# A change to a kernel

A Trainium2 kernel in raw Bass. Each change is traced through the code before it is run; then its result is given, and at the end why.

## The inputs

From the reference program:

~~~python
D_MODEL = 1024
BATCH = 1
SEQ = 512
DEPTH = 1
CHUNK = 64
QBLK = 128
ATT_HEADS = 16
ATT_HEAD_DIM = 64
ATT_WIDTH = ATT_HEADS * ATT_HEAD_DIM
POOL_WINDOWS = (2, 4, 8, 16)
POOL_GROUPS = len(POOL_WINDOWS)
POOL_WIDTH = D_MODEL
POOL_GROUP_DIM = POOL_WIDTH // POOL_GROUPS
SSM_EXPAND = 2
SSM_INNER = SSM_EXPAND * D_MODEL
SSM_HEAD_DIM = 64
SSM_HEADS = SSM_INNER // SSM_HEAD_DIM
SSM_GROUPS = 4
SSM_HEADS_PER_GROUP = SSM_HEADS // SSM_GROUPS
SSM_STATE = 128
SSM_CONV = 4
SSM_CONV_DIM = SSM_INNER + 2 * SSM_GROUPS * SSM_STATE
N_BRANCHES = 3
N_EXPERTS = 16
N_EXPERT_GROUPS = 4
EXPERTS_PER_GROUP = N_EXPERTS // N_EXPERT_GROUPS
TOP_K = 2
EXPERT_DFF = 512
MOE_BLOCK = 256
DEEPNORM_ALPHA = (2 * DEPTH) ** 0.25
DEEPNORM_BETA = (8 * DEPTH) ** -0.25
LN_EPS = 1e-5
RMS_EPS = 1e-6
IN_SPLITS = (ATT_WIDTH, ATT_WIDTH, ATT_WIDTH, ATT_HEADS, POOL_WIDTH,
             SSM_INNER, SSM_CONV_DIM, SSM_HEADS, N_BRANCHES * D_MODEL)
IN_WIDTH = sum(IN_SPLITS)
DEPTH_2 = 2
def setup_inputs(seed=0):
    out = dict(first_inputs(seed))
    for name, value in second_inputs(seed + 1).items():
        if name != "x":
            out[name + "_2"] = value
    return out
def setup_inputs(seed=0):
    import zlib
    import numpy as np
    out = dict(_drawn_inputs(seed))
    spreads = {}
    factors = {'b_forget': 44.68,
     'pool_scale': 3.384,
     'conv_b': 8.0,
     'd_skip': 6.687,
     'ssm_norm_w': 3.836,
     'b_ada': 2.943,
     'ln_ffn_b': 2.697,
     'mla_q_norm_2': 8.0,
     'mla_kv_norm_2': 8.0,
     'ssm_log_dt_2': 61.976,
     'ssm_a_re_2': 64.0,
     'ssm_a_im_2': 55.736,
     'ssm_b_re_2': 64.0,
     'ssm_b_im_2': 64.0,
     'ssm_c_re_2': 64.0,
     'ssm_c_im_2': 64.0,
     'ssm_b_glu_2': 64.0,
     'mlp_b1_2': 8.0,
     'mlp_b2_2': 6.092,
     'mod_mix_b_2': 8.0,
     'mod_ffn_b_2': 5.072,
     'ln_mix_b_2': 3.735,
     'ln_ffn_b_2': 3.889}
    for name, (base, spread) in spreads.items():
        noise = np.random.default_rng([zlib.crc32(name.encode()), seed]).standard_normal(out[name].shape)
        drawn = base * np.exp(spread * noise) if base else spread * noise
        out[name] = __import__('jax').numpy.asarray(drawn.astype(out[name].dtype))
    for name, factor in factors.items():
        out[name] = (out[name] * factor).astype(out[name].dtype)
    return out
~~~

## The kernel

This version passes the check below. Parts that the changes do not touch are left out, as marked.

~~~python
from contextlib import ExitStack, contextmanager
import math
import concourse.bass as bass
from concourse import mybir
F32 = mybir.dt.float32
I32 = mybir.dt.int32
F32R = mybir.dt.float32r
ALU = mybir.AluOpType
ACT = mybir.ActivationFunctionType
AX = mybir.AxisListType
P = 128
D = 1024
KD = D // P
T = 512
TB = T // P
# ... lines 16 to 18 left out
HT = HALF // P
# ... lines 20 to 51 left out
K2 = DF2 // P
# ... lines 53 to 79 left out
class Steps:
    def __init__(self, eng, sem, base=0):
        self.eng, self.sem, self.base, self.n = eng, sem, base, 0
    def __call__(self, ins):
        ins.then_inc(self.sem, 1)
        self.n += 1
        self.eng.wait_ge(self.sem, self.base + self.n)
    def start(self, ins):
        ins.then_inc(self.sem, 1)
        self.n += 1
        return self.n
    def after(self, n):
        self.eng.wait_ge(self.sem, self.base + n)
class Kernel:
    def __init__(self, nc, stack, ins):
        self.nc, self.stack, self.ins = nc, stack, ins
# ... lines 96 to 107 left out
    def sb(self, name, shape, dt=F32, stack=None):
        row = 4 * math.prod(shape[1:])
        return (stack or self.stack).enter_context(self.nc.sbuf_tensor(name, shape, dt, align_bytes=ALIGN if row >= ALIGN else 32))
# ... lines 111 to 134 left out
    k.eps_ln = k.sb("eps_ln", [P, 1])
# ... lines 136 to 166 left out
        total, mean, var, rstd = (sb(n, [P, TB]) for n in ("total", "mean", "var", "rstd"))
# ... lines 168 to 370 left out
                dve.tensor_scalar(mean[:, b:b + 1], total[:, b:b + 1], -1.0 / D, None, ALU.mult).then_inc(s["mean_ready"], 1)
# ... lines 372 to 379 left out
                dve.tensor_scalar(xt[:, b, :], xt[:, b, :], mean[:, b:b + 1], rstd[:, b:b + 1], ALU.add, ALU.mult).then_inc(s["scaled"], 1)
# ... lines 381 to 397 left out
    for j, first in enumerate((Q0, K0, V0)):
# ... lines 399 to 401 left out
def columns(w, first, n=STRIP):
# ... lines 403 to 411 left out
        self.sources, self.first = [], {}
# ... lines 413 to 456 left out
    SEMS = ("raw_loaded0", "raw_loaded1", "raw_loaded2", "raw_loaded3", "high_done", "low_done", "half_used", "x_high", "x_low")
    PRIMED = ("low_done", "half_used")
    def __init__(self, k, s, sb, parts=None):
# ... lines 460 to 464 left out
    def load(self, sp, n, src, base=0):
# ... lines 466 to 496 left out
    def __init__(self, k, block, s, sb, w, x=None, then=None, x_parts=None, ahead=None, parts=None):
# ... lines 498 to 549 left out
        def turn(n):
            pe.wait_ge(s["probs_done"], base + n + 1)
            if n >= 2:
                pe.wait_ge(s["turned_copied"], base + n - 1)
            for kb in range(units[n][1] + 1):
                mm = pe.transpose(ps[:, 3 + n % 2, kb * P:(kb + 1) * P], p_tiles[:, n % 3, kb * P:(kb + 1) * P], k.ident[:])
            mm.then_inc(s["turned"], 1)
# ... lines 557 to 606 left out
        def copy_turned(n):
            b = units[n][1]
            act.wait_ge(s["turned"], base + n + 1)
            if n >= 2:
                act.wait_ge(s["weighed"], 1 + base + n - 1)
            act.activation(pt_tiles[:, n % 2, 0:(b + 1) * P], ps[:, 3 + n % 2, 0:(b + 1) * P], ACT.Copy).then_inc(s["turned_copied"], 1)
# ... lines 613 to 633 left out
        bias = sb("bias", [HEADS, 1])
# ... lines 635 to 731 left out
            def turn(i, b):
                if b == 0 and i > 0:
                    pe.wait_ge(s["turned_copied"], UNITS * i)
                    sum_mod(i - 1)
                for hh in range(2):
                    unit = UNITS * i + 2 * b + hh
                    pe.wait_ge(s["probs_done"], unit + 1)
                    if unit >= 2:
                        pe.wait_ge(s["turned_copied"], unit - 1)
                    for kb in range(b + 1):
                        mm = pe.transpose(ps[:, 4 + hh, kb * P:(kb + 1) * P], p_tiles[:, unit % 4, kb * P:(kb + 1) * P], k.ident[:])
                    mm.then_inc(s["turned"], 1)
# ... lines 744 to 838 left out
            def copy_turned(i, b):
                for hh in range(2):
                    unit, n = UNITS * i + 2 * b + hh, (b + 1) * P
                    act.wait_ge(s["turned"], unit + 1)
                    if unit >= 2:
                        act.wait_ge(s["weighed"], (unit - 2) // 2 + 1)
                    act.activation(pt_tiles[:, hh, 0:n], ps[:, 4 + hh, 0:n], ACT.Copy).then_inc(s["turned_copied"], 1)
# ... lines 846 to 979 left out
    tiles = [("conv", 0, c) for c in range(NC_SSM)]
# ... lines 981 to 1002 left out
    tiles = ssm_tiles()
# ... lines 1004 to 1019 left out
        flat = k.w[:].rearrange("p s n -> p (s n)")
# ... lines 1021 to 1032 left out
        room = plain[:, 0].rearrange("p v k n -> p (v k n)")
# ... lines 1034 to 1040 left out
        row = sb("row", [P, DEEP - 1, T])
        row = [row[:, h, :] for h in range(DEEP - 1)] + [flat[:, 3 * KD * STRIP - T:]]
# ... lines 1043 to 1521 left out
        src = columns(self.w[n % 2 * HK * P:(n % 2 + 1) * HK * P, :], (ADA_FIRST + n // 2) * STRIP)
# ... lines 1523 to 1570 left out
    last = branch == 2
    STRIP_AT = (1, 3, 4, 5, 6, 8, 9, 10)
    done = 2 if last else 0
# ... lines 1574 to 1583 left out
        tiles = lambda n: range(n % PER * HT, (n % PER + 1) * HT)
# ... lines 1585 to 1741 left out
        tiles = lambda n: range(n % PER * HT, (n % PER + 1) * HT)
# ... lines 1743 to 1846 left out
    norm_sems = [f"norm_{x}" for x in TokenNorm.SEMS]
# ... lines 1848 to 1877 left out
            def scaled(first, last):
                for c in range(first, last):
                    act.activation(k.x[:, c, :], k.x[:, c, :], ACT.Copy, scale=alpha).then_inc(s["x_scaled"], 1)
# ... lines 1881 to 1950 left out
        for first, col in ((0, shift + KD), (SHIFT, shift)):
# ... lines 1952 to 1958 left out
        sem = lambda n: k.stack.enter_context(k.nc.semaphore(n))
# ... lines 1960 to 1974 left out
        self.done = {at: i + 1 for i, at in enumerate(order)}
# ... lines 1976 to 2035 left out
        both_b, row_pair, room = sb("both_b", [P, 2, D]), m.xg[0:2, 1, :], sb("room", [P, 2, D])
        spare = m.xg[:, 0, :]
        onehot, place, turn = spare[:, 0:T].rearrange("p (b n) -> p b n", b=TB), spare[:, T:T + P], spare[:, T + P:T + 2 * P]
        above = spare[:, T + 2 * P:].rearrange("p (g n o) -> p g n o", g=TB * GR, n=EG)
        shift_b, scale_b = both_b[:, 0, :], both_b[:, 1, :]
        neg_bias, centre, mean, square, var, root = (sb(n, [P, w]) for n, w in
                                                     (("neg_bias", 1), ("centre", TB), ("mean", TB), ("square", TB), ("var", TB), ("root", TB)))
# ... lines 2043 to 2056 left out
        cnt, over, end, late = (sb(n, [P, NE]) for n in ("cnt", "over", "end", "late"))
# ... lines 2058 to 2230 left out
            def scaled(c):
                dve.tensor_tensor(k.x[:, c, :], k.x[:, c, :], rstd, ALU.mult).then_inc(s["scaled"], 1)
# ... lines 2233 to 2262 left out
            dve.scalar_tensor_tensor(out=var[:], in0=var[:], scalar=1.0 / D, in1=square[:], op0=ALU.mult, op1=ALU.subtract).then_inc(s["var_ready"], 1)
# ... lines 2264 to 2397 left out
            def turn(n):
                pe.wait_ge(m.x_loaded[n % 2], 16 * (n // 2 + n % 2))
                for c in range(KD):
                    mm = pe.transpose(ps[:, c // 4, c % 4 * P:(c % 4 + 1) * P], xg[:, n % 2, c * P:(c + 1) * P], k.ident[:])
                mm.then_inc(s["x_turned"], 1)
# ... lines 2403 to 2528 left out
            dve.tensor_tensor(t[:], ps[:, 2, :], sig[:], ALU.mult).then_inc(s["gated"], 1)
# ... lines 2530 to 2544 left out
                dve.tensor_tensor(t[:], ps[:, 2, :], sig[:], ALU.mult).then_inc(s["gated"], 1)
# ... lines 2546 to 2582 left out
        mean, var, root = (sb(n, [P, TB]) for n in ("mean", "var", "root"))
# ... lines 2584 to 2659 left out
        self.done = k.stack.enter_context(k.nc.semaphore("latent_loaded"))
# ... lines 2661 to 2663 left out
def latent_stage(k, loads, cq, ckv, k_pe, cos, sin):
    ps = k.ps
    half = ROPE // 2
    with k.stage("latent", "freq_ready", "pos_loaded", "h_ready", "pos_ready", "angle_done", "vec_step", "sin_done", "proj_done", "sq_done", "ms_done", "log_done",
# ... lines 2668 to 2673 left out
        root = sb("root", [P, 2, T])
        raw, swapped = sb("raw", [ROPE, T]), sb("swapped", [ROPE, T])
        NORMS = ((QL, 0, 2, "mla_q_norm_2"), (KVL, 2, 1, "mla_kv_norm_2"))
# ... lines 2677 to 2751 left out
def rotate(step, dve, out, src, raw, swapped, cos, sin, scale, last=None):
    half = ROPE // 2
# ... lines 2754 to 2776 left out
def latent_attention_stage(k, cq, ckv, k_pe, cos, sin, o_parts, ahead):
    ps = k.ps
    scale = 1.0 / math.sqrt(NOPE + ROPE)
    H = MLA_HEADS
    with k.stage("latent_attention", "w_loaded0", "w_loaded1", "qp_done", "qn_done", "kn_done", "v_done", "qn_copied", "kn_copied", "v_copied", "rope_step",
# ... lines 2782 to 2784 left out
        last = u.LAST
# ... lines 2786 to 2827 left out
            def turn(g):
                pe.wait_ge(s["probs_done"], g + 1)
                if g >= 2:
                    pe.wait_ge(s["turned_copied"], g - 1)
                for kb in range(g % TB + 1):
                    mm = pe.transpose(ps[:, 3 + g % 2, kb * P:(kb + 1) * P], u.p[:, g % 3, kb * P:(kb + 1) * P], k.ident[:])
                mm.then_inc(s["turned"], 1)
# ... lines 2835 to 2869 left out
        def _(act):
# ... lines 2871 to 2891 left out
            def copy_turned(g):
                n = u.width(g)
                act.wait_ge(s["turned"], g + 1)
                if g >= 2:
                    act.wait_ge(s["weighed"], g - 1)
                act.activation(u.pt[:, g % 2, 0:n], ps[:, 3 + g % 2, 0:n], ACT.Copy).then_inc(s["turned_copied"], 1)
# ... lines 2898 to 2915 left out
        def _(dve):
# ... lines 2917 to 2930 left out
            def normalise(g):
# ... lines 2932 to 2934 left out
                row = u.p[:, g % 3, 0:u.width(g)]
# ... lines 2936 to 2964 left out
H_SCALE, H_SHIFT, X_SCALE, X_SHIFT, N_SCALE, N_SHIFT, O_SCALE, O_SHIFT, ROOM = range(9)
class TokenNorm:
    SEMS = ("sum_ready", "shift_done", "shifted", "d_added", "squared", "q_added", "mean_done", "var_done", "spread", "var_ready", "log_done",
# ... lines 2968 to 2971 left out
        self.shift, self.mean, self.var = (k.ps[:, bank + j, :] for j in range(3))
# ... lines 2973 to 2981 left out
        pe.matmul(self.mean, ones, self.d_sum, start=True, stop=False)
        pe.wait_ge(s["q_added"], KD - 3)
        pe.matmul(self.var, ones, self.q_sum, start=True, stop=False)
# ... lines 2985 to 3001 left out
        act.activation(self.q_sum, self.mean, ACT.Square, scale=1.0 / D).then_inc(s["spread"], 1)
# ... lines 3003 to 3005 left out
        act.activation(self.rstd, self.rstd, ACT.Ln, bias=self.k.eps_ln[:]).then_inc(s["log_done"], 1)
        act.wait_ge(s["log_done"], 1)
        act.activation(self.rstd, self.rstd, ACT.Exp, scale=-0.5).then_inc(s["root_done"], 1)
# ... lines 3009 to 3020 left out
        before = self.x[:, 0, :] if c == 1 else self.d_sum
        dve.tensor_tensor(self.d_sum, before, self.x[:, c, :], ALU.add).then_inc(s["d_added"], 1)
    def dve_add_square(self, dve, c):
        s = self.s
        dve.wait_ge(s["squared"], c + 1)
        if c >= 2:
            dve.wait_ge(s["q_added"], c - 1)
        before = self.sq[:, 0, :] if c == 1 else self.q_sum
# ... lines 3029 to 3042 left out
    def dve_centre(self, dve, c):
# ... lines 3044 to 3046 left out
        dve.scalar_tensor_tensor(out=x, in0=self.mean, scalar=-1.0 / D, in1=x, op0=ALU.mult, op1=ALU.add).then_inc(s["centred"], 1)
    def dve_var(self, dve):
        s = self.s
        dve.wait_ge(s["var_done"], 1)
        dve.scalar_tensor_tensor(out=self.rstd, in0=self.var, scalar=1.0 / D, in1=self.q_sum, op0=ALU.mult,
                                 op1=ALU.subtract).then_inc(s["var_ready"], 1)
    def dve_scale(self, dve, c):
        s, x = self.s, self.x[:, c, :]
        if c == 0:
            dve.wait_ge(s["root_done"], 1)
# ... lines 3057 to 3091 stand in the diff
            odd, half = {PRODUCT_11: (0, 0), PRODUCT_21: (1, 0), PRODUCT_22: (1, 1)}[q]
            a = self.block(odd, half)[tiles]
        else:
            a = {PRODUCT_TWO: self.two, PRODUCT_THREE: self.three, PRODUCT_RIGHT: self.right, PRODUCT_FOUR: self.four}[q]
            a = a.rearrange("(s p) n -> s p n", p=P)[tiles]
        return a.rearrange("s p n -> p s n")
PRODUCT_11, PRODUCT_THREE, PRODUCT_RIGHT, PRODUCT_FOUR, PRODUCT_TWO, PRODUCT_22, PRODUCT_21 = range(7)
def tail_stage(k, layer, w_mix, x_parts, big, divided, ahead, beside, later):
    ps, w1, w2 = k.ps, k.ins["mlp_w1_2"][layer], k.ins["mlp_w2_2"][layer]
    mix, ffn = 48 + 24 * layer, 96 + 24 * layer
    STEPS, RES = 2, KD // HT
    HK = K2 // STEPS
    UP, GROUPS = HK // HT, KD // HT
    PER = UP + 2 * GROUPS
    N = RES + STEPS * PER
# ... lines 3107 to 3109 left out
    norm_sems = [f"{a}_{x}" for a in ("mix", "ffn") for x in TokenNorm.SEMS]
    with k.stage(name, "high_done", "low_done", "tile_done", "cols_step", "x_scaled", "evicted", "h_done", "x_high", "x_low", "x_ready",
                 "relu_done", "squared", "hidden_high", "hidden_low", "added", "next_high", "next_low",
                 *norm_sems, *S5Parameters.SEMS) as (block, s, sb):
# ... lines 3114 to 3188 left out
        def _(pe):
            def three(n, f, kk, x):
# ... lines 3191 to 3243 left out
        def _(act):
# ... lines 3245 to 3249 left out
            def affine(c, at, norm, parts_before):
# ... lines 3251 to 3253 left out
                act.activation(q[:, c % 2, :], k.x[:, c, :], ACT.Identity, scale=vec[:, at, c:c + 1],
                               bias=vec[:, at + 1, c:c + 1]).then_inc(s["h_done"], 1)
                act.wait_ge(s["h_done"], parts_before + c + 1)
                act.activation(h_parts[:, 0, c], q[:, c % 2, :], ACT.Copy).then_inc(s["x_high"], 1)
            def residual(c, at):
                act.activation(k.x[:, c, :], k.x[:, c, :], ACT.Identity, scale=vec[:, at, c:c + 1],
                               bias=vec[:, at + 1, c:c + 1]).then_inc(s["x_ready"], 1)
# ... lines 3261 to 3326 left out
        def _(dve):
# ... lines 3328 to 3360 left out
                    dve.tensor_tensor(q[:, c % 2, :], r[:, c % 2, :], r[:, c % 2, :], ALU.mult).then_inc(s["squared"], 1)
            def hidden_low(n):
# ... lines 3363 to 3365 left out
                    dve.tensor_tensor(hidden[:, 1, c], q[:, c % 2, :], hidden[:, 0, c].bitcast(F32), ALU.subtract).then_inc(s["hidden_low"], 1)
# ... lines 3367 to 3416 left out
def closing_stage(k, layer, w_mix, x_parts, big, divided, sums, out):
    ps, w1 = k.ps, k.ins["mlp_w1_2"][layer]
    mix, ffn = 48 + 24 * layer, 96 + 24 * layer
    RES, STEPS, UP, DOWN = KD // HT, 4, 4, 7
    N = RES + STEPS * (UP + DOWN)
# ... lines 3422 to 3424 left out
    PAIRS = STEPS * UP
    norm_sems = [f"mix_{x}" for x in TokenNorm.SEMS]
    FIRST, BEFORE, SECOND, BEHIND, LEFT, ALL, ACROSS, SIDE = range(8)
    STATIONARY = {PRODUCT_11: BEFORE, PRODUCT_THREE: ALL, PRODUCT_TWO: LEFT, PRODUCT_21: BEHIND, PRODUCT_22: ACROSS, PRODUCT_RIGHT: SIDE,
                  PRODUCT_FOUR: SECOND}
    BANK = {PRODUCT_11: 4, PRODUCT_THREE: 6, PRODUCT_RIGHT: 4, PRODUCT_FOUR: 2, PRODUCT_TWO: 6, PRODUCT_22: 4, PRODUCT_21: 0}
    KEPT = (PRODUCT_FOUR, PRODUCT_21)
    READ = [p for p in range(DOWN) if p not in KEPT]
    PER_STEP = 2 * len(READ)
    def reads(i, q, j):
# ... lines 3435 to 3441 stand in the diff
        q = e[:, 0:4].rearrange("p (c h) t -> p c (h t)", c=2)
# ... lines 3443 to 3449 stand in the diff
        b1 = k.places["mlp_b1_2"][0] + layer * K2
        gate_mix, gate_ffn = mix + 2 * KD, ffn + 2 * KD
        wide = k.h.rearrange("p c t -> p (c t)")
        gate, gain, shift = (wide[:, j * D:(j + 1) * D] for j in range(3))
        def z(t, half):
            return z_late[:, t - 2, half] if t >= 2 else k.big_plain[:, t, 14 + half, :]
        def z_row(t):
            return z_late[:, t - 2].rearrange("p h n -> p (h n)") if t >= 2 else k.big_plain[:, t, 14:16, :].rearrange("p h n -> p (h n)")
        def total(q, j):
            if q == PRODUCT_THREE:
                return sums_room[:, j, :]
            return z(*{PRODUCT_11: (2 + j, 0), PRODUCT_22: (2 + j, 1), PRODUCT_RIGHT: (j, 0), PRODUCT_TWO: (j, 1)}[q])
        def x_tile(t, half):
            return k.x[:, 4 * half:4 * half + 4, t * P:(t + 1) * P]
# ... lines 3464 to 3502 left out
        def _(sp):
            k.clear(sp)
            sp.dma_start(k.gate_row.rearrange("o (c p) -> p (o c)", p=P), k.mod[:, gate_ffn:gate_ffn + KD], allow_slow_non_contiguous=True).then_inc(s["gate_stored"], 16)
            for n in range(4, N):
                sp.wait_ge(s["tile_done"], tiles_to(n - 4))
                sp.dma_start(raw(n), source(n)).then_inc(k.raw_loaded[n % 4], 16)
                if n == N - DOWN + 3:
                    sp.wait_ge(s["gate_stored"], 16)
                    sp.dma_start(gate, k.gate_row.to_broadcast([P, D])).then_inc(s["gate_loaded"], 16)
                if n == N - DOWN + 4:
                    for dst, src in ((gain, k.ins["ln_ffn_g_2"][layer:layer + 1]), (shift, k.ins["ln_ffn_b_2"][layer:layer + 1])):
                        sp.dma_start(dst, src.to_broadcast([P, D])).then_inc(s["rows_loaded"], 16)
            for j in range(2):
                sp.wait_ge(s["row_ready"], j + 1)
                sp.dma_start(out[0, j * P:(j + 1) * P, :], z_row(j)).then_inc(s["stored"], 16)
            for j in range(2):
                sp.wait_ge(s["row_ready"], 2 + j + 1)
                sp.dma_start(out[0, (2 + j) * P:(3 + j) * P, :], z_row(2 + j)).then_inc(s["stored"], 16)
            sp.wait_ge(s["stored"], 16 * TB)
        @block.gpsimd
        def _(pool):
            step = Steps(pool, s["cols_step"])
# ... lines 3525 to 3529 left out
            step(pool.tensor_tensor(vec[:, H_SHIFT], vec[:, H_SHIFT], shift_f, ALU.add))
            step(pool.tensor_scalar(vec[:, X_SCALE], g1, ALPHA_2, None, ALU.mult))
# ... lines 3532 to 3537 stand in the diff
                for j, (w, v) in enumerate(((0, 0), (0, 1), (1, 0))):
                    mm = pe.matmul(ps[:, bank(n, f), :], w_part(n, w)[:, kk, f * P:(f + 1) * P], x[:, v, kk, :],
                                   start=(kk == 0 and j == 0), stop=(kk == KD - 1 and j == 2))
                return mm
            def products(n, x):
                for f in range(HT):
                    if n > SECOND_UP:
                        i, m = up(n)
                        if UP * i + m >= UP:
                            pe.wait_ge(s["relu_done"], HT * (UP * i + m - 1) + f + 1)
                        if i > 0 and m == 1:
                            pe.wait_ge(s["z_step"], reads(i - 1, PRODUCT_TWO, f))
                    for kk in range(KD):
                        mm = three(n, f, kk, x)
# ... lines 3552 to 3558 left out
            def room(i, q, j):
                if q == PRODUCT_11:
                    if i > 0:
                        pe.wait_ge(s["z_step"], reads(i - 1, PRODUCT_22, j))
                    if i == 1:
                        pe.wait_ge(s["x_copied"], 2 * TB)
                elif q == PRODUCT_THREE:
                    pe.wait_ge(s["relu_done"], HT * min(UP * (i + 1) + 1, PAIRS))
                elif q not in KEPT:
                    pe.wait_ge(s["z_step"], reads(i, {PRODUCT_RIGHT: PRODUCT_11, PRODUCT_TWO: PRODUCT_THREE, PRODUCT_22: PRODUCT_RIGHT}[q], j))
            def down_products(n):
                i, q = down(n)
                pe.wait_ge(s["relu_done"], HT * UP)
# ... lines 3572 to 3577 left out
            def first_two(n):
                i, q = down(n)
                for v in range(2):
                    pe.wait_ge(s["low_done"], n + v + 1)
                    for j in range(2):
                        room(i, q + v, j)
                        for kt in range(3):
                            pe.wait_ge(s["hidden_low"], UP * i + kt + 1)
                            down_three(n + v, i, q + v, j, kt)
                pe.wait_ge(s["hidden_low"], UP * i + 4)
# ... lines 3588 to 3590 left out
            def turn(g):
                t, half = g // 2, g % 2
                if g >= 2:
                    pe.wait_ge(s["x_copied"], g - 1)
                for c in range(4):
                    mm = pe.transpose(ps[:, 4 + g % 2, c * P:(c + 1) * P], k.x[:, 4 * half + c, t * P:(t + 1) * P], k.ident[:])
                mm.then_inc(s["x_turned"], 1)
# ... lines 3598 to 3606 left out
            for kk in range(KD):
                pe.wait_ge(s["x_low"], kk + 1)
                for n in (RES, SECOND_UP):
                    for f in range(HT):
                        mm = three(n, f, kk, h_parts)
                        if kk == KD - 1:
                            mm.then_inc(s["tile_done"], 1)
            for n in range(SECOND_UP + 1, N):
                pe.wait_ge(s["low_done"], n + 1)
# ... lines 3616 to 3627 stand in the diff
                    down_products(n)
        @block.scalar
        def _(act):
# ... lines 3631 to 3635 left out
            def affine(c, at, norm):
# ... lines 3637 to 3639 left out
                act.activation(q[:, c % 2, :], k.x[:, c, :], ACT.Identity, scale=vec[:, at, c:c + 1],
                               bias=vec[:, at + 1, c:c + 1]).then_inc(s["h_done"], 1)
                act.wait_ge(s["h_done"], c + 1)
                act.activation(h_parts[:, 0, c], q[:, c % 2, :], ACT.Copy).then_inc(s["x_high"], 1)
            def residual(c):
                act.activation(k.x[:, c, :], k.x[:, c, :], ACT.Identity, scale=vec[:, X_SCALE, c:c + 1],
                               bias=vec[:, X_SHIFT, c:c + 1]).then_inc(s["x_ready"], 1)
# ... lines 3647 to 3658 stand in the diff
            def copy_turned(g):
                t, half = g // 2, g % 2
                act.wait_ge(s["x_turned"], g + 1)
                act.activation(x_tile(t, half), ps[:, 4 + g % 2, :].rearrange("p (c n) -> p c n", n=P), ACT.Copy).then_inc(s["x_copied"], 1)
# ... lines 3663 to 3666 left out
            for c in range(KD):
                act.activation(k.x[:, c, :], k.x[:, c, :], ACT.Identity, scale=vec[:, O_SCALE, c:c + 1],
                               bias=vec[:, O_SHIFT, c:c + 1]).then_inc(s["x_scaled"], 1)
# ... lines 3670 to 3684 left out
            for n in range(RES, N):
# ... lines 3686 to 3689 left out
                if up(n):
                    i, m = up(n)
                    if i == 0 or m > 0:
                        hidden_high(UP * i + m)
                    if i == 0:
# ... lines 3695 to 3721 stand in the diff
                dve.tensor_tensor(w_part(n, 1), raw_half(k, n), w_part(n, 0).bitcast(F32), ALU.subtract).then_inc(s["low_done"], 1)
            def evict(c):
                dve.wait_ge(s["tile_done"], c + 1)
                dve.wait_ge(s["x_scaled"], c + 1)
                step(dve.scalar_tensor_tensor(out=k.x[:, c, :], in0=ps[:, c, :], scalar=k.mod[:, gate_mix + c:gate_mix + c + 1],
                                              in1=k.x[:, c, :], op0=ALU.mult, op1=ALU.add))
            def x_low(c):
# ... lines 3729 to 3740 stand in the diff
                comb(dve.tensor_tensor(e[:, ALL], e[:, LEFT], e[:, BEFORE], ALU.subtract))
                dve.tensor_tensor(e[:, ACROSS], e[:, ALL], e[:, BEHIND], ALU.add).then_inc(s["combined"], 1)
            def hidden_low(g):
                dve.wait_ge(s["hidden_high"], g + 1)
                dve.tensor_tensor(hidden_slice(g % UP, 1), e[:, 1:], hidden_slice(g % UP, 0).bitcast(F32), ALU.subtract).then_inc(s["hidden_low"], 1)
            def add(n):
                i, p = down(n)
                sums_step.after(sums_step.n)
                for j in range(2):
                    dve.wait_ge(s["tile_done"], HT * n + j + 1)
                    y = ps[:, BANK[p] + j, :]
                    if i == 0:
                        sums_step.start(dve.tensor_copy(total(p, j), y))
                    else:
                        sums_step.start(dve.tensor_tensor(total(p, j), total(p, j), y, ALU.add))
            def both(q):
                if q == PRODUCT_THREE:
                    return sums_room[:]
                late, half = {PRODUCT_11: (True, 0), PRODUCT_22: (True, 1), PRODUCT_RIGHT: (False, 0), PRODUCT_TWO: (False, 1)}[q]
                return z_late[:, :, half] if late else k.big_plain[:, 0:2, 14 + half, :]
            def join(dst, src, op):
# ... lines 3762 to 3776 stand in the diff
                end.after(end.n)
                dve.bn_aggr(agg[:, t, :], stats[:, t].rearrange("p h n -> p (h n)")).then_inc(s["mean_ready"], 1)
            def take(q, n):
                dve.wait_ge(s["tile_done"], tiles_to(n))
                at = BANK[down(n)[1]]
                joined(dve.tensor_tensor(both(q), both(q), ps[:, at:at + 2, :], ALU.add))
            def last_step(n):
                i, p = down(n)
                if p in READ[:3]:
                    add(n)
                    sums_step.after(sums_step.n)
                    if p == PRODUCT_11:
                        join(PRODUCT_THREE, PRODUCT_11, ALU.add)
                    elif p == PRODUCT_THREE:
                        join(PRODUCT_22, PRODUCT_THREE, ALU.subtract)
                    else:
# ... lines 3793 to 3821 stand in the diff
                        end(dve.tensor_tensor(r[:, j, :], ps[:, BANK[p] + j, :], gate_of(0), ALU.mult))
# ... lines 3823 to 3833 stand in the diff
            low(1)
            for n in range(RES):
# ... lines 3836 to 3855 left out
            for n in range(RES, N):
                if up(n):
                    i, m = up(n)
                    combine(UP * i + m)
                    if i == 0 or m > 0:
# ... lines 3861 to 3867 stand in the diff
                    i, p = down(n)
                    if i == STEPS - 1:
                        last_step(n)
# ... lines 3871 to 3874 left out
                    if p == DOWN - 1 and i + 1 < STEPS:
                        hidden_low(UP * (i + 1))
class S5Tables:
    def __init__(self, k, decay):
        room = k.big_plain.rearrange("p v c t -> p (v c t)")
# ... lines 3880 to 3883 left out
        self.turn = room[:, 3 * n:3 * n + 2 * S5_TILES * S5_CHUNKS].rearrange("p (r j t) -> p r j t", r=2, j=S5_TILES)
        self.decay = decay.rearrange("p (j t) -> p j t", j=S5_TILES)
        self.responses = k.nc.dram_tensor("s5_kernels", (P, 2 * S5_TILES * GC), F32, kind="Internal").ap()
S5_PART = 8
class S5Parameters:
    SEMS = ("dt_loaded", "b_loaded", "exp_done", "vec_step", "part_ready", "part_stored")
    TURNS = S5_TILES // S5_PART
    V_TILES = 4
    VS = S5_TILES // V_TILES
    PARTS = VS + TURNS
    def __init__(self, k, sb):
        J, C = S5_TILES, S5_CHUNK
# ... lines 3896 to 3901 left out
        self.room = sb("s5_room", [P, 2 * J * GC])
# ... lines 3903 to 3906 left out
        self.turn = self.room[:].rearrange("p (r j t) -> p r j t", r=2, j=S5_PART)
        self.v = self.room[:].rearrange("p (r j l c) -> p r j l c", r=2, j=self.V_TILES, l=C)
        self.lr, self.li = (k.cols[:, k.places[n][0]:k.places[n][0] + J] for n in ("ssm_a_re_2", "ssm_a_im_2"))
        self.turns_out = k.nc.dram_tensor("s5_rotations", (P, 2 * J * S5_CHUNKS), F32, kind="Internal").ap()
        self.v_out = k.nc.dram_tensor("s5_inputs", (P, 2 * J * C * GC), F32, kind="Internal").ap()
# ... lines 3912 to 3921 left out
    def store(self, sp, s, part):
        sp.wait_ge(s["part_ready"], part + 1)
        if part < self.VS:
            q, h = divmod(part, 2)
            dst = self.v_out.rearrange("p (q r h n) -> p q r h n", q=S5_TILES // S5_PART, r=2, h=2)[:, q, :, h]
        else:
            dst = self.turns_out.rearrange("p (r q n) -> p r q n", r=2, q=self.TURNS)[:, :, part - self.VS]
# ... lines 3929 to 3983 left out
    def spins(self):
        one = [self.rc, self.rs]
        for n in range(3):
            two = [self.spin[:, n, r, :] for r in range(2)]
            complex_product(self.step, self.dve, two, one, one, [P, S5_TILES], self.tmp)
            one = two
    def turn_first(self, part):
        step, dve, turn, mine = self.step, self.dve, self.turn, slice(part * S5_PART, (part + 1) * S5_PART)
# ... lines 3992 to 3998 left out
    def turn_double(self, n, last=False):
        J, turn, count = S5_PART, self.turn, n - 1 if last else n
# ... lines 4001 to 4008 left out
        self.turn_double(32, last=True)
# ... lines 4010 to 4043 left out
class S5Responses:
    SEMS = ("d_loaded", "zeroed", "vec_step", "c_turned", "c_copied", "x_out", "v_loaded")
    PART = S5_PART
    def __init__(self, k, par, room, sb):
        J = S5_TILES
# ... lines 4049 to 4054 left out
    def v(self, q):
        n = self.PART * S5_CHUNK * GC
        flat = (self.k.x[:], self.k.h)[q // 2].rearrange("p k t -> p (k t)")
# ... lines 4058 to 4068 left out
    def load_v(self, sp, half):
        dst = (self.k.x[:], self.k.h)[half].rearrange("p k t -> p (k t)")
# ... lines 4071 to 4081 left out
    def copy_c(self, act):
        k, s = self.k, self.s
        for r in range(2):
            act.wait_ge(s["c_turned"], r + 1)
            src = k.ps[:, 4 + r, :].rearrange("p (j c) -> p j c", c=GC)
            act.activation(self.c[:, r], src, ACT.Copy, scale=1.0 if r == 0 else -1.0).then_inc(s["c_copied"], 1)
        act.wait_ge(s["zeroed"], 1)
        for r in range(2):
            for g2, side in enumerate(S5_SIDES):
                src = k.ps[side, 4 + r, :].rearrange("p (j c) -> p j c", c=GC)
# ... lines 4092 to 4113 left out
def complex_product(step, dve, out, a, b, shape, room, sign=1):
    room = room[:, 0:math.prod(shape[1:])]
    if len(shape) > 2:
        names = "xyz"[:len(shape) - 1]
        room = room.rearrange(f"p ({' '.join(names)}) -> p {' '.join(names)}", **dict(zip(names, shape[1:])))
# ... lines 4119 to 4125 left out
def s5_stage(k, tab, par, resp, u, g, g_parts, parts, raw):
    ps = k.ps
    J, C, JQ = S5_TILES, S5_CHUNK, S5_PART
# ... lines 4129 to 4145 left out
        room = k.h.rearrange("p k t -> p (k t)")
# ... lines 4147 to 4423 left out
def glu_stage(k, g, g_parts, z_parts, ahead, parts):
    ps, w = k.ps, k.ins["ssm_w_glu_2"][0]
    N = D // HALF
# ... lines 4427 to 4478 left out
            def gated(n):
                for c in range(n * HT, (n + 1) * HT):
                    dve.wait_ge(s["sig_done"], c + 1)
                    if c >= 2:
                        dve.wait_ge(s["z_low"], c - 1)
                    dve.tensor_tensor(z[:, c % 2, :], g[:, c, :], sig[:, c % 2, :], ALU.mult).then_inc(s["gated"], 1)
                for c in range(n * HT, (n + 1) * HT):
                    dve.wait_ge(s["z_high"], c + 1)
                    dve.tensor_tensor(z_parts[:, 1, c], z[:, c % 2, :], z_parts[:, 0, c].bitcast(F32), ALU.subtract).then_inc(s["z_low"], 1)
# ... lines 4488 to 4666 left out
~~~

## The check

Each version is built for the chip and then run in the instruction-level simulator with its race detector on. The run must end, and the outputs must be finite and agree with the reference within bounds. A version can fail by a data race, a semaphore race, a deadlock, NaN or inf, wrong values, a read of memory that it has not written, or a refusal by the build. The simulator fills memory that was never written with NaN and refuses most reads of bytes that still belong to an earlier tile.

## Change 1, to the kernel above

~~~diff
--- before.py
+++ after.py
@@ -3057,35 +3057,29 @@
         dve.wait_ge(s["centred"], c + 1)
         dve.tensor_tensor(x, x, self.rstd, ALU.mult).then_inc(s["normed"], 1)
 class WeightSums:
-    SEMS = ("sum_two", "sum_three", "sum_right", "sum_four")
     def __init__(self, k, name, w):
         self.blocks = w.rearrange("(s two p) n -> two s p n", two=2, p=P)
-        self.sem = {x: k.stack.enter_context(k.nc.semaphore(x)) for x in self.SEMS}
+        self.formed = k.stack.enter_context(k.nc.semaphore("sums_formed"))
         rows = K2 // 2 * P
         self.two, self.three, self.right, self.four = (k.nc.dram_tensor(f"{name}_{x}", (rows, STRIP), F32, kind="Internal").ap()
                                                        for x in ("two", "three", "right", "four"))
     def block(self, odd, half):
         return self.blocks[odd][:, :, half * STRIP:(half + 1) * STRIP]
     def form(self, pool):
-        s = self.sem
-        view = lambda t: t.rearrange("(s p) n -> s p n", p=P)
-        two, three, right, four = (view(t) for t in (self.two, self.three, self.right, self.four))
-        pool.dma_start(two, self.block(0, 0)).then_inc(s["sum_two"], 16)
-        pool.dma_start(right, self.block(0, 1)).then_inc(s["sum_right"], 16)
-        pool.wait_ge(s["sum_two"], 16)
-        pool.dma_start(two, self.block(0, 1), accum_op=ALU.add).then_inc(s["sum_two"], 16)
-        pool.wait_ge(s["sum_right"], 16)
-        pool.dma_start(right, self.block(1, 1), accum_op=ALU.add).then_inc(s["sum_right"], 16)
-        pool.wait_ge(s["sum_two"], 32)
-        pool.dma_start(three, two).then_inc(s["sum_three"], 16)
-        pool.wait_ge(s["sum_three"], 16)
-        pool.dma_start(three, self.block(1, 1), accum_op=ALU.add).then_inc(s["sum_three"], 16)
-        pool.wait_ge(s["sum_three"], 32)
-        pool.dma_start(four, three).then_inc(s["sum_four"], 16)
-        pool.wait_ge(s["sum_four"], 16)
-        pool.dma_start(four, self.block(1, 0), accum_op=ALU.add).then_inc(s["sum_four"], 16)
-        pool.wait_ge(s["sum_right"], 32)
-        pool.wait_ge(s["sum_four"], 32)
+        n = 0
+        for i in range(K2 // KD):
+            tiles = slice(i * KD // 2, (i + 1) * KD // 2)
+            two, three, right, four = (t.rearrange("(s p) n -> s p n", p=P)[tiles] for t in (self.two, self.three, self.right, self.four))
+            for dst, src in ((two, self.block(0, 0)[tiles]), (right, self.block(0, 1)[tiles]), (three, None), (four, None)):
+                if src is None:
+                    src = two if dst is three else three
+                pool.dma_start(dst, src).then_inc(self.formed, 16)
+                n += 1
+                pool.wait_ge(self.formed, 16 * n)
+                last = self.block(*((0, 1) if dst is two else (1, 0) if dst is four else (1, 1)))[tiles]
+                pool.dma_start(dst, last, accum_op=ALU.add).then_inc(self.formed, 16)
+                n += 1
+                pool.wait_ge(self.formed, 16 * n)
     def source(self, i, q):
         tiles = slice(i * KD // 2, (i + 1) * KD // 2)
         if q in (PRODUCT_11, PRODUCT_21, PRODUCT_22):
@@ -3435,7 +3429,7 @@
         return PER_STEP * i + 2 * READ.index(q) + j + 1
     with k.stage("closing", "high_done", "low_done", "tile_done", "cols_step", "x_scaled", "evicted", "h_done", "x_high", "x_low", "x_ready",
                  "relu_done", "squared", "comb_step", "combined", "hidden_high", "hidden_low", "z_step", "x_turned", "x_copied", "gate_stored",
-                 "gate_loaded", "rows_loaded", "joined", "mean_ready", "log_done", "root_done", "last_step", "row_ready", "stored", *norm_sems) as (block, s, sb):
+                 "gate_loaded", "rows_loaded", "joined", "scaled", "x_late", "x_early", "early_summed", "mean_done", "var_ready", "mean_ready", "log_done", "root_done", "last_step", "row_ready", "stored", *norm_sems) as (block, s, sb):
         parts = divided
         h_parts = k.hp2
         r, e = sb("r", [P, 2, T]), sb("e", [P, 8, HTOK])
@@ -3443,7 +3437,7 @@
         sums_room = sb("sums", [P, 2, T])
         z_late = sb("z_late", [P, 2, 2, STRIP])
         stats, agg = sb("stats", [P, TB, 2, 6]), sb("agg", [P, TB, 2])
-        root = sb("root", [P, TB])
+        root, nmean, var = sb("root", [P, TB]), sb("nmean", [P, 2]), sb("var", [P, 2])
         vec = k.vec
         mix_norm = TokenNorm(k, s, "mix", 0, r, sums_room[:, 0, :], sums_room[:, 1, :])
         loads = [k.raw_base[slot] for slot in range(4)]
@@ -3532,6 +3526,13 @@
             step(pool.tensor_tensor(vec[:, ROOM], b2, gate_f, ALU.mult))
             step(pool.tensor_scalar(vec[:, X_SHIFT], sh1, ALPHA_2, None, ALU.mult))
             step(pool.tensor_tensor(vec[:, X_SHIFT], vec[:, X_SHIFT], vec[:, ROOM], ALU.add))
+            pool.wait_ge(s["x_copied"], 2 * TB)
+            for first, done, ready in ((2, "x_late", 2), (0, "x_early", 4)):
+                pool.wait_ge(s["scaled"], ready)
+                for t in (first, first + 1):
+                    pool.dma_start(z(t, 0).rearrange("p (c n) -> p c n", n=P), x_tile(t, 0), accum_op=ALU.add).then_inc(s[done], 16)
+            for done in ("x_late", "x_early"):
+                pool.wait_ge(s[done], 32)
         @block.tensor
         def _(pe):
             def three(n, f, kk, x):
@@ -3616,12 +3617,12 @@
                 if up(n):
                     products(n, h_parts)
                     g = UP * up(n)[0] + up(n)[1] - UP - 1
-                    if 0 <= g < TB:
+                    if 0 <= g < 2:
                         if g == 0:
                             pe.wait_ge(s["x_ready"], KD)
                             pe.wait_ge(s["z_step"], PER_STEP)
-                        turn(2 * g)
-                        turn(2 * g + 1)
+                        for t in range(4 * g, 4 * g + 4):
+                            turn(t)
                 elif n == N - DOWN:
                     first_two(n)
                 elif n != N - DOWN + 1:
@@ -3647,12 +3648,15 @@
             def relu(n):
                 i, m = up(n)
                 g = UP * i + m
-                if g:
-                    act.wait_ge(s["squared"], g)
                 for f in range(HT):
                     act.wait_ge(s["tile_done"], HT * n + f + 1)
                     at = b1 + HT * g + f
                     act.activation(r[:, f, :], ps[:, bank(n, f), :], ACT.Relu, bias=k.cols[:, at:at + 1]).then_inc(s["relu_done"], 1)
+                if g:
+                    act.wait_ge(s["hidden_low"], g)
+                for f in range(HT):
+                    act.wait_ge(s["relu_done"], HT * g + f + 1)
+                    act.activation(q[:, f, :], r[:, f, :], ACT.Square).then_inc(s["squared"], 1)
             def hidden_high(g):
                 act.wait_ge(s["combined"], g + 1)
                 act.activation(hidden_slice(g % UP, 0), e[:, 1:], ACT.Copy).then_inc(s["hidden_high"], 1)
@@ -3695,27 +3699,38 @@
                         residual(2 * m)
                         residual(2 * m + 1)
                     g = UP * i + m - UP - 1
-                    if 0 <= g < TB:
-                        copy_turned(2 * g)
-                        copy_turned(2 * g + 1)
+                    if 0 <= g < 2:
+                        for t in range(4 * g, 4 * g + 4):
+                            copy_turned(t)
                 else:
                     i, p = down(n)
                     if p == DOWN - 1 and i + 1 < STEPS:
                         act.wait_ge(s["tile_done"], tiles_to(n))
                         hidden_high(UP * (i + 1))
-            def root_of(t):
-                act.wait_ge(s["mean_ready"], t + 1)
-                act.activation(root[:, t:t + 1], agg[:, t, 1:2], ACT.Ln, bias=k.eps_ln[:]).then_inc(s["log_done"], 1)
+            def root_of(t, variance, scale):
+                if t < 2:
+                    act.wait_ge(s["var_ready"], t + 1)
+                else:
+                    act.wait_ge(s["mean_ready"], t - 1)
+                act.activation(root[:, t:t + 1], variance, ACT.Ln, scale=scale, bias=k.eps_ln[:]).then_inc(s["log_done"], 1)
                 act.wait_ge(s["log_done"], t + 1)
                 act.activation(root[:, t:t + 1], root[:, t:t + 1], ACT.Exp, scale=-0.5).then_inc(s["root_done"], 1)
-            for t in range(TB):
-                root_of(t)
+            act.wait_ge(s["x_early"], 32)
+            act.wait_ge(s["early_summed"], 2)
+            room = e[:, 0:4].rearrange("p v t -> p (v t)")
+            for t in range(2):
+                act.activation(room, z_row(t), ACT.Copy, scale=-1.0 / D, accum_out=nmean[:, t:t + 1]).then_inc(s["mean_done"], 1)
+                act.wait_ge(s["mean_done"], t + 1)
+                act.activation(room, z_row(t), ACT.Square, bias=nmean[:, t:t + 1], accum_out=var[:, t:t + 1]).then_inc(s["var_ready"], 1)
+                root_of(t, var[:, t:t + 1], 1.0 / D)
+            for t in range(2, TB):
+                root_of(t, agg[:, t, 1:2], 1.0)
         @block.vector
         def _(dve):
             step = Steps(dve, s["evicted"])
             comb = Steps(dve, s["comb_step"])
             sums_step = Steps(dve, s["z_step"])
-            joined = Steps(dve, s["joined"])
+            joined, scale_step, early = (Steps(dve, s[x]) for x in ("joined", "scaled", "early_summed"))
             end = Steps(dve, s["last_step"])
             def low(n):
                 dve.wait_ge(s["high_done"], n + 1)
@@ -3729,12 +3744,7 @@
                 dve.wait_ge(s["x_high"], c + 1)
                 dve.tensor_tensor(h_parts[:, 1, c], q[:, c % 2, :], h_parts[:, 0, c].bitcast(F32), ALU.subtract).then_inc(s["x_low"], 1)
             def combine(g):
-                dve.wait_ge(s["relu_done"], HT * (g + 1))
-                if g:
-                    dve.wait_ge(s["hidden_low"], g)
-                flat = e[:, 0:4].rearrange("p (c h) t -> p c (h t)", c=2)
-                dve.tensor_tensor(flat, r[:], r[:], ALU.mult).then_inc(s["squared"], 1)
-                dve.wait_ge(s["squared"], g + 1)
+                dve.wait_ge(s["squared"], HT * (g + 1))
                 n = comb.start(dve.tensor_tensor(e[:, LEFT], e[:, FIRST], e[:, SECOND], ALU.subtract))
                 comb.start(dve.tensor_tensor(e[:, SIDE], e[:, BEFORE], e[:, FIRST], ALU.subtract))
                 comb.after(n)
@@ -3762,15 +3772,16 @@
                 joined(dve.tensor_tensor(both(dst), both(dst), both(src), op))
             def gate_of(half):
                 return gate[:, half * STRIP:(half + 1) * STRIP]
-            def gated(q):
-                first, half = {PRODUCT_11: (2, 0), PRODUCT_22: (2, 1), PRODUCT_RIGHT: (0, 0), PRODUCT_TWO: (0, 1)}[q]
+            def scaled(q):
+                half = {PRODUCT_11: 0, PRODUCT_22: 1, PRODUCT_RIGHT: 0, PRODUCT_TWO: 1}[q]
                 for j in range(2):
-                    joined.start(dve.tensor_tensor(total(q, j), total(q, j), gate_of(half), ALU.mult))
+                    scale_step.start(dve.tensor_tensor(total(q, j), total(q, j), gate_of(half), ALU.mult))
+            def with_residual(q, done):
+                first = {PRODUCT_22: 2, PRODUCT_TWO: 0}[q]
                 for j in range(2):
-                    joined.after(joined.n - (1 if j == 0 else 0))
+                    scale_step.after(scale_step.n - 1 + j)
                     row = total(q, j).rearrange("p (c n) -> p c n", n=P)
-                    end.start(dve.tensor_tensor(row, row, x_tile(first + j, half), ALU.add))
-                end.after(end.n)
+                    done.start(dve.tensor_tensor(row, row, x_tile(first + j, 1), ALU.add))
             def statistics(t, half):
                 end.start(dve.bn_stats(stats[:, t, half, :], z(t, half)))
             def mean(t):
@@ -3793,29 +3804,25 @@
                         join(PRODUCT_RIGHT, PRODUCT_THREE, ALU.add)
                         join(PRODUCT_TWO, PRODUCT_RIGHT, ALU.subtract)
                         dve.wait_ge(s["gate_loaded"], 16)
-                        dve.wait_ge(s["x_copied"], 2 * TB)
-                        gated(PRODUCT_11)
+                        scaled(PRODUCT_11)
                 elif p == PRODUCT_FOUR:
                     take(PRODUCT_RIGHT, n)
-                    gated(PRODUCT_RIGHT)
-                    for t in range(2):
-                        statistics(t, 0)
+                    scaled(PRODUCT_RIGHT)
                 elif p == PRODUCT_TWO:
+                    dve.wait_ge(s["x_copied"], 2 * TB)
                     take(PRODUCT_TWO, n)
+                    scaled(PRODUCT_TWO)
+                    with_residual(PRODUCT_TWO, early)
                     take(PRODUCT_22, n)
-                    gated(PRODUCT_TWO)
-                    for t in range(2):
-                        statistics(t, 1)
-                    for t in range(2):
-                        mean(t)
                 elif p == PRODUCT_22:
                     take(PRODUCT_22, n)
-                    gated(PRODUCT_22)
+                    scaled(PRODUCT_22)
+                    with_residual(PRODUCT_22, end)
+                    end.after(end.n)
                     for t in range(2, TB):
                         statistics(t, 1)
+                    dve.wait_ge(s["x_late"], 32)
                     dve.wait_ge(s["rows_loaded"], 32)
-                    for t in range(2):
-                        last_norm(t)
                 else:
                     for j in range(2):
                         dve.wait_ge(s["tile_done"], HT * n + j + 1)
@@ -3823,11 +3830,15 @@
                         end(dve.tensor_tensor(z(2 + j, 0), z(2 + j, 0), r[:, j, :], ALU.add))
                         statistics(2 + j, 0)
                         mean(2 + j)
-                    for t in range(2, TB):
+                    for t in range(TB):
                         last_norm(t)
             def last_norm(t):
-                dve.wait_ge(s["mean_ready"], t + 1)
-                end(dve.scalar_tensor_tensor(out=z_row(t), in0=z_row(t), scalar=agg[:, t, 0:1], in1=gain, op0=ALU.subtract, op1=ALU.mult))
+                if t < 2:
+                    dve.wait_ge(s["mean_done"], t + 1)
+                else:
+                    dve.wait_ge(s["mean_ready"], t - 1)
+                mean_of, op = (nmean[:, t:t + 1], ALU.add) if t < 2 else (agg[:, t, 0:1], ALU.subtract)
+                end(dve.scalar_tensor_tensor(out=z_row(t), in0=z_row(t), scalar=mean_of, in1=gain, op0=op, op1=ALU.mult))
                 dve.wait_ge(s["root_done"], t + 1)
                 dve.scalar_tensor_tensor(out=z_row(t), in0=z_row(t), scalar=root[:, t:t + 1], in1=shift, op0=ALU.mult, op1=ALU.add).then_inc(s["row_ready"], 1)
             dve.sem_inc(s["low_done"], 1)
@@ -3861,7 +3872,7 @@
                         hidden_low(UP * i + m)
                     if SECOND_UP + 1 < n + AHEAD < N:
                         low(n + AHEAD)
-                    if (i, m) == (STEPS - 1, 2):
+                    if (i, m) == (STEPS - 1, 1):
                         sums_step.after(sums_step.n)
                         join(PRODUCT_22, PRODUCT_TWO, ALU.add)
                 else:
~~~

### Trace

1. Hunks in order.
- `WeightSums`: four semaphores become `formed`; `form` now works in slices of KD/2 tiles, over the DRAM tensors two, right, three and four.
- Stage semaphores: adds `scaled`, `x_late`, `x_early`, `early_summed`, `mean_done`, `var_ready`.
- SBUF: adds `nmean` and `var`, [P,2] each.
- Pool: four accumulating DMAs add `x_tile(t, 0)` into `z(t, 0)`.
- PE and ACT: transposes 0..7 (banks 4, 5) run in two groups of four.
- ACT `relu`: now also squares `r` into `q` (e[:,0:4]) and counts `squared`.
- ACT tail: rows 0 and 1 get mean and variance by `accum_out`, with scratch e[:,0:4]. `root_of` changes its waits.
- DVE `combine`: loses its multiply and its `hidden_low` wait.
- DVE tail: `gated` splits into `scaled` and `with_residual`; `statistics` and `mean` go for rows 0 and 1.
- `last_norm`: handles all four rows in the last branch, with new waits.
- The join of PRODUCT_22 with PRODUCT_TWO moves from m = 2 to m = 1.

2. `form`. STEPS·UP = 16 pairs of HT tiles. With K2 = 32 and KD = 8, `K2 // KD` = 4 trips of 4 tiles cover 16 tiles, which equals `rows`/P. In a trip, two = b00+b01, right = b01+b11, three = two+b11, four = three+b10, the old sums. Each DMA is followed by `pool.wait_ge(self.formed, 16 * n)`, so each accumulate sees landed data; n ends at 32, value 512. `dst is two` compares the same local objects. This closes inside the method; who else would use the old semaphores is left out.

3. ACT square. Does relu(g) overwrite `r` while Square(g-1) still reads it, now that the `squared` wait is gone? Between them ACT runs `hidden_high(g-1)`, which waits `combined` ≥ g. `combine(g-1)` waits `squared` ≥ 2g, so both squares are done. For m = 0, i > 0, `hidden_high(UP*i)` runs at DOWN-1, before relu(UP*i+1). Closed. RAW: `act.wait_ge(s["relu_done"], HT * g + f + 1)` closes it.

4. Does Square(0) overwrite `q` while DVE's x_low still reads it, since g = 0 has no wait? relu(0) waits `tile_done`, PE's last matmul there follows `pe.wait_ge(s["x_low"], kk + 1)` with kk = 7, and x_low is counted on completion of the read. Closed. For g ≥ 1, `hidden_low` ≥ g shows the readers of e are done. DVE's writes to e[4..7] get the same order through `squared`. g = 15 follows the same rule.

5. Is there a cycle from ACT waiting on `hidden_low`? hidden_low(g-1) needs only hidden_high(g-1), which ACT issued one tile earlier, or at DOWN-1 for a step's first pair. The printed lines close no cycle; placement of `high` is left out.

6. Transposes. g = 4(i-1)+m-1 takes 0 at (1,1) and 1 at (1,2): turns 0..3, then 4..7. turn(2) waits `x_copied` ≥ 1, turn(7) waits ≥ 6, and ACT's copies use the same grouping. `z_step` ≥ PER_STEP = 10 guards banks 4 and 5 first. The total is 8, matching `2 * TB`. Closed.

7. Pool DMAs. `scaled` counts PRODUCT_11 → 1,2 (z(2,0), z(3,0)), RIGHT → 3,4 (z(0,0), z(1,0)), TWO → 5,6, 22 → 7,8. Pool waits 2, then 4, so each destination is already multiplied. `x_copied` ≥ 8 covers the source. Each pair's semaphore is waited at its full 32. DVE next touches z(2,0) in the last branch, after `dve.wait_ge(s["x_late"], 32)`. The Trainium skill says an accumulating DMA must come from GpSimd and must not overlap another access to its bytes; meanwhile DVE works on half 1 only. Closed.

8. Arithmetic of the join move. At (3,1), `sums_step.after(sums_step.n)` covers step 2's sums, and neither operand changes between m = 1 and m = 2. In `last_step` for TWO, `scaled(PRODUCT_TWO)` precedes `take(PRODUCT_22, n)`, but that take reads PSUM and both(22), not the scaled row. `scale_step.after(scale_step.n - 1 + j)` gives 5 then 6 before the residual additions. Closed.

9. ACT statistics. Inputs z_row(0), z_row(1) need both halves: `x_early` ≥ 32 and `early_summed` ≥ 2 give them. Scratch e[:,0:4]: PE's last-step down matmuls required hidden_low, DVE waited `tile_done` after them, then raised `early_summed`; closed. Copy with scale -1/D accumulates the negative mean; `mean_done` precedes its use as bias; Square's accumulator divided by D plus eps gives the root. Values fit. Rows 2 and 3: mean(2), mean(3) give `mean_ready` 1, 2, and the waits use t-1. Closed.

10. `last_norm` for rows 0 and 1. DVE lines: `dve.wait_ge(s["mean_done"], t + 1)` then `scalar_tensor_tensor(out=z_row(t), in0=z_row(t), scalar=mean_of, in1=gain, ...)`, an in-place write. ACT lines: the Copy raises `mean_done`, then `act.activation(room, z_row(t), ACT.Square, ...)` reads z_row(t) and raises `var_ready`. Question: what orders DVE's write after that read? For t = 0, `mean_done` = 1 is raised before Square(0) starts. `var_ready` is waited by ACT alone. `root_done` ≥ 1, which would follow Square(0), is waited by DVE only after the first write. For t = 1, DVE has seen `root_done` ≥ 1 and `mean_done` ≥ 2; both can hold before Square(1) reads.

11. Could another path order it? In the last branch DVE waits `tile_done` from PE, its own `end` counts, and earlier `x_late` and `rows_loaded` from DMAs. None is raised by anything that waits for Square(0) or Square(1): PE waits on no ACT count from the tail, and SP only waits on `row_ready` afterwards. In practice PRODUCT_22 and PRODUCT_21 matmuls give ACT time, so the values would probably be right, but that is timing and no semaphore. The old code did statistics and the in-place write both on DVE, with `mean_ready` following the statistics, so the hazard is new. It stays open: a read and a write of the same 4 KiB rows on two engines with no order.

12. Remaining places. `last_norm(2)` and `(3)`: ACT reads only agg there, not z_row, so they are clean. The second write of each row follows `end(...)` and `root_done` ≥ t+1. Stores follow `row_ready` 1..4 in order. `nmean` and `var` are written by accumulators before their reads. Growth is a few bytes.

13. Weighing. Sums, counts, transposes and DMA accumulates close. The unordered pair is ACT's Square read of z_row(0) and z_row(1) against DVE's in-place first write in `last_norm`, with `mean_done` raised too early to cover it. Forecast: a data race report; the remaining doubt is whether the detector credits counts already raised by the time of the wait.

Verdict before the run: it fails with a data race (chance of passing: 17 in 100).

### Result

The version failed with a data race.

~~~text
RaceCondition: Single-core race (core 0)
WRITE(big_plain_13563) without proper synchronization with prior op READ(big_plain_13563) which is Activation instruction #1528, but this WRITE is only synchronized with Activation instructions through #1527.
Prior Instruction I-23470 : ACT Activation wait:S[closing_mean_done]>=1 out=[dt.float32@closing_e_set:[[2048, 128], [1, 1024]], dt.float32@closing_var_set:[[2, 128], [1, 1]]] in=[dt.float32@big_plain_13563_set+7168:[[16384, 128], [1, 1024]], dt.float32@closing_nmean_set:[[2, 128], [1, 1]], 1, 0] func=ActivationFunctionType.Square  update:S[closing_var_ready]++1
Current Instruction I-24001 : DVE TensorScalarPtr wait:S[closing_mean_done]>=1 out=[dt.float32@big_plain_13563_set+7168:[[16384, 128], [1, 1024]]] in=[dt.float32@big_plain_13563_set+7168:[[16384, 128], [1, 1024]], dt.float32@closing_nmean_set:[[2, 128], [1, 1]], dt.float32@h_parts_second_plain_13564_set+1024:[[8192, 128], [1, 1024]]] op0=AluOpType.add reverse0=False op1=AluOpType.mult reverse1=False apply_transpose=False is_tensor_scalar_addr=False is_scalar_tensor_tensor=True is_tensor_tensor_scan=False negate_second_output=False  update:S[closing_last_step]++1
~~~

## Trying a fix

Step 10 found it: in `last_norm`, `closing_mean_done` >= 1 orders DVE's write I-24001 of big_plain_13563 only through Activation #1527, while the `Square` read I-23470 is #1528 and raises `closing_var_ready`. DVE must wait for that count; the one line covers rows 0 and 1.

~~~diff
--- before.py
+++ after.py
@@ -3835,5 +3835,5 @@
             def last_norm(t):
                 if t < 2:
-                    dve.wait_ge(s["mean_done"], t + 1)
+                    dve.wait_ge(s["var_ready"], t + 1)
                 else:
                     dve.wait_ge(s["mean_ready"], t - 1)
~~~

`var_ready` >= t + 1 is raised by the `Square` that last reads `z_row(t)`. That `Square` itself waited for `mean_done`, so `nmean` is ready too. ACT reaches it from `x_early` and `early_summed`, both independent of `last_norm`, so no cycle arises. ACT waits for count 1 before the second `Square`, so the uncounted increment is ordered. The remaining risk is a fault in rows 2 and 3 or in the values, which the race hid. Chance of passing: 88 in 100.

The patched version passed the check.

The run confirms that waiting on `var_ready` for rows 0 and 1 removes the race, and that it hid no second fault in rows 2 and 3 or in the values; the patched version was not run on a chip. The patch cures the fault. The try's "must" is too strict: `root_done` >= t + 1, which ACT raises after the same `Square`, would order the write as well. The patch gives up only the overlap of DVE's first write with `Square` on the same row, which was the fault itself. ACT's statistics and all else of the change stay, and no other printed place needs mending.

## Why change 1 failed

An in-place write has to be ordered after the last read on the other engine, by the count of that read or by one ordered after it; a count raised by an earlier instruction there does not cover it. The rule comes from the message and the Trainium skill's architecture page: engines run in parallel unless a semaphore orders them. Before the change, DVE took the statistics itself, `end.after(end.n)` and `mean_ready` preceded the in-place write, and ACT read only `agg`.

On a chip DVE could change the row under the Square and spoil the variance; whether timing would hide it was not run.

The trace in hindsight. Step 10 decided it, and step 11 ruled out another ordering path.

Step 7 is false where it says "meanwhile DVE works on half 1 only". Once `scaled` reaches 2, Pool adds into z(2, 0) and z(3, 0) while DVE may run `take(PRODUCT_RIGHT, n)` and `scaled(PRODUCT_RIGHT)` on z(0, 0) and z(1, 0), which are half 0 of other rows. The bytes stay disjoint, so its closure holds.

Steps 3 and 5 place `relu` calls that stand in left-out lines. The result settles step 13's doubt: the detector does not credit `mean_done` for the later Square. The patched version keeps everything else, so the doubts of steps 2 and 5 gave no failure there.

To carry over. When statistics of a row move to another engine that reads the row twice, check that the in-place overwrite is ordered after the last read, by its count or one that follows it; the count that delivers the first result is not enough.
